# A change to a kernel

A Trainium2 kernel in Tile. Each change is traced through the code before it is run; then its result is given, and at the end why.

## The inputs

From the reference program:

~~~python
D_MODEL = 1024
BATCH = 1
SEQ = 512
DEPTH = 1
ROPE_THETA = 500000.0
EPS = 1e-6
Q_BLOCK = 128
D_FF = 2816
MLA_HEADS = 8
MLA_Q_RANK = 256
MLA_KV_RANK = 128
MLA_NOPE = 64
MLA_ROPE = 32
MLA_V = 64
MLA_WIDTH = MLA_HEADS * MLA_V
DIFF_HEADS = 4
DIFF_HEAD_DIM = 64
DIFF_ROT = DIFF_HEAD_DIM // 4
DIFF_WIDTH = DIFF_HEADS * 2 * DIFF_HEAD_DIM
IN_SPLITS = (MLA_Q_RANK, MLA_KV_RANK, MLA_ROPE, DIFF_WIDTH, DIFF_WIDTH, DIFF_WIDTH, D_MODEL, D_MODEL)
IN_COLS = sum(IN_SPLITS)
kernel_name = "hybrid_mla_diffattn_gated_macaron"
_first_inputs = setup_inputs
_narrow_inputs = setup_inputs
~~~

The reference program's inputs, by name, type and shape:

~~~text
x: float32 [1, 512, 1024]
positions: int32 [1, 512]
ffn1_norm: float32 [1, 1024]
ffn1_w_gate: float32 [1, 1024, 2816]
ffn1_w_up: float32 [1, 1024, 2816]
ffn1_w_down: float32 [1, 2816, 1024]
mix_norm: float32 [1, 1024]
w_in: float32 [1, 1024, 4000]
mla_q_norm: float32 [1, 256]
mla_w_uq: float32 [1, 256, 768]
mla_kv_norm: float32 [1, 128]
mla_w_ukv: float32 [1, 128, 1024]
diff_lam_q1: float32 [1, 64]
diff_lam_k1: float32 [1, 64]
diff_lam_q2: float32 [1, 64]
diff_lam_k2: float32 [1, 64]
diff_subln: float32 [1, 128]
w_proj_mla: float32 [1, 512, 1024]
w_proj_diff: float32 [1, 512, 1024]
w_out: float32 [1, 1024, 1024]
ffn2_norm: float32 [1, 1024]
ffn2_w_gate: float32 [1, 1024, 2816]
ffn2_w_up: float32 [1, 1024, 2816]
ffn2_w_down: float32 [1, 2816, 1024]
final_norm: float32 [1024]
~~~

## The kernel

This version passes the check below.

~~~python
import math
from contextlib import ExitStack
import concourse.bass as bass
import concourse.tile as tile
from concourse import mybir
from concourse._compat import with_exitstack
F32 = mybir.dt.float32
F32R = mybir.dt.float32r
I32 = mybir.dt.int32
AF = mybir.ActivationFunctionType
ALU = mybir.AluOpType
AX = mybir.AxisListType
P = 128
T = 512
NB = T // P
DM = 1024
KT = DM // P
FF = 2816
FT = FF // P
EPS = 1e-6
NH = 8
NOPE = 64
ROPE = 32
VD = 64
DH = 4
HD = 64
ROT = 16
MLA_SCALE = (NOPE + ROPE) ** -0.5
DIFF_SCALE = HD ** -0.5
LAM_INIT = 0.8 - 0.6 * math.exp(-0.3 * 0)
TWO_PI = 2.0 * math.pi
C1 = 6.28125
C2 = TWO_PI - C1
PI_LO = 3.1415925
MAGIC = 12582912.0
RSQRT_MAGIC = float(0x5F3759DF)
BIG = 1e30
BF16 = mybir.dt.bfloat16
EN = mybir.EngineType
WARM = 10
WARM2 = 8
CUT = 448
MLA_LAG = 2
MLA_FILL = (3, 2)
DIFF_FILL = 3
def as_f32(ap):
    return ap.bitcast(F32)
@with_exitstack
def hybrid_layer_kernel(ctx: ExitStack, tc: tile.TileContext, x, positions,
                        ffn1_norm, ffn1_w_gate, ffn1_w_up, ffn1_w_down, mix_norm, w_in,
                        mla_q_norm, mla_w_uq, mla_kv_norm, mla_w_ukv,
                        diff_lam_q1, diff_lam_k1, diff_lam_q2, diff_lam_k2, diff_subln,
                        w_proj_mla, w_proj_diff, w_out,
                        ffn2_norm, ffn2_w_gate, ffn2_w_up, ffn2_w_down, final_norm,
                        rope_const, out):
    nc = tc.nc
    vec, act, pool, pe = nc.vector, nc.scalar, nc.gpsimd, nc.tensor
    const = ctx.enter_context(tc.tile_pool(name="const", bufs=1))
    small = ctx.enter_context(tc.tile_pool(name="small", bufs=4))
    wraw = ctx.enter_context(tc.tile_pool(name="wraw", bufs=2))
    wspl = ctx.enter_context(tc.tile_pool(name="wspl", bufs=3))
    psum = ctx.enter_context(tc.tile_pool(name="psum", bufs=2, space=bass.MemoryType.PSUM))
    BANKS = dict(gb=2, sc=3, tp=2, pv=1)
    def bank(tag="gb"):
        return psum.tile([P, T], F32, name="bank_" + tag, tag=tag, bufs=BANKS[tag])
    ident = const.tile([P, P], F32, name="ident")
    pool.memset(ident, 1.0)
    pool.affine_select(out=ident, in_=ident, compare_op=ALU.is_equal, fill=0.0, base=0,
                       pattern=[[-1, P]], channel_multiplier=1)
    ones = const.tile([P, 1], F32, name="ones")
    pool.memset(ones, 1.0)
    cmask = const.tile([P, T], F32, name="cmask")
    pool.memset(cmask, 0.0)
    pool.affine_select(out=cmask[:, T - P:T], in_=cmask[:, T - P:T], compare_op=ALU.is_ge, fill=-BIG,
                       base=0, pattern=[[-1, P]], channel_multiplier=1)
    def load(view, eng=None):
        _, a, b = view.shape
        t = wraw.tile([P, a, b], F32, name="raw", tag="raw")
        (eng or nc.sync).dma_start(out=t, in_=view)
        return t
    def split(src, eng=None):
        shape = list(src.shape)
        hi = wspl.tile(shape, F32R, name="whi", tag="whi")
        lo = wspl.tile(shape, F32R, name="wlo", tag="wlo")
        act.copy(hi, src)
        (eng or vec).tensor_tensor(out=lo, in0=src, in1=as_f32(hi), op=ALU.subtract)
        return hi, lo
    def kview(w, c0, c1):
        return w[0].rearrange("(a p) n -> p a n", p=P)[:, :, c0:c1]
    def mm3(ps, wh, wl, xh, xl, start, stop):
        pe.matmul(ps, wl, xh, start=start, stop=False)
        pe.matmul(ps, wh, xh, start=False, stop=False)
        pe.matmul(ps, wh, xl, start=False, stop=stop)
    def gemm(ps, whl, sel, xs):
        wh, wl = whl
        n = len(xs)
        for k, (xh, xl) in enumerate(xs):
            mm3(ps, sel(wh, k), sel(wl, k), xh, xl, k == 0, k == n - 1)
    def gemm_steps(ps, whl, sel, xs):
        wh, wl = whl
        n = len(xs)
        for k, (xh, xl) in enumerate(xs):
            mm3(ps, sel(wh, k), sel(wl, k), xh, xl, k == 0, k == n - 1)
            if k < n - 1:
                yield
    def kcols(w, k):
        return w[:, k, :]
    gain_groups = (((ffn1_norm, "ffn1", 8),),
                   ((mix_norm, "mix", 8), (ffn2_norm, "ffn2", 8), (mla_q_norm, "q", 2), (mla_kv_norm, "kv", 1),
                    (diff_subln, "sub", 1)))
    gains = {}
    def load_gains(where, group, eng):
        rows = sum(n for _, _, n in group)
        grow = where.tile([rows, P], F32, name="grow", tag=f"grow{rows}")
        r0 = 0
        for ap, name, n in group:
            eng.dma_start(out=grow[r0:r0 + n, :], in_=ap.rearrange("o (a p) -> (o a) p", p=P))
            r0 += n
        return grow
    def turn_gains(group, grow):
        rows = grow.shape[0]
        gc = const.tile([P, rows], F32, name="gc", tag=f"gc{rows}")
        ps = bank("pv")
        pe.transpose(ps[:, 0:rows], grow, ident[0:rows, 0:rows])
        vec.tensor_copy(gc, ps[:, 0:rows])
        r0 = 0
        for _, name, n in group:
            gains[name] = gc[:, r0:r0 + n]
            r0 += n
    def gain(name, k):
        return gains[name][:, k:k + 1]
    def rsqrt_cols(ssq, inv_n, n, name):
        v = small.tile([P, n], F32, name="rs_v")
        vec.tensor_scalar(out=v, in0=ssq, scalar1=inv_n, scalar2=EPS, op0=ALU.mult, op1=ALU.add)
        i = small.tile([P, n], I32, name="rs_i")
        vec.tensor_scalar(out=i, in0=v.bitcast(I32), scalar1=1, scalar2=None, op0=ALU.logical_shift_right)
        y = small.tile([P, n], F32, name=name, tag="rs_y")
        vec.tensor_scalar(out=y.bitcast(I32), in0=i, scalar1=-1.0, scalar2=RSQRT_MAGIC,
                          op0=ALU.mult, op1=ALU.add)
        h = small.tile([P, n], F32, name="rs_h")
        vec.tensor_scalar(out=h, in0=v, scalar1=-0.5, scalar2=None, op0=ALU.mult)
        for _ in range(3):
            t = small.tile([P, n], F32, name="rs_t")
            vec.tensor_tensor(out=t, in0=y, in1=y, op=ALU.mult)
            vec.tensor_tensor(out=t, in0=t, in1=h, op=ALU.mult)
            vec.scalar_tensor_tensor(out=y, in0=t, scalar=1.5, in1=y, op0=ALU.add, op1=ALU.mult)
        return y
    def bcast_cols(r):
        ps = bank("sc")
        for tb in range(NB):
            pe.matmul(ps[:, tb * P:(tb + 1) * P], r[:, tb:tb + 1].broadcast_to([P, P]), ident,
                      start=True, stop=True)
        return ps
    def ssq_cols(sq):
        ps = bank("sc")
        for tb in range(NB):
            pe.matmul(ps[:, tb:tb + 1], sq[:, tb * P:(tb + 1) * P], ones, start=True, stop=True)
        return ps[:, 0:NB]
    Rb = const.tile([P, T], F32, name="Rb")
    dram = ctx.enter_context(tc.tile_pool(name="dram", bufs=1, space=bass.MemoryType.DRAM))
    x1d = dram.tile([KT, P, T], F32, name="x1d")
    xg_stack = ExitStack()
    xgp = xg_stack.enter_context(tc.tile_pool(name="xgp", bufs=KT))
    ffn1_stack = ExitStack()
    xpool = ffn1_stack.enter_context(tc.tile_pool(name="xpool", bufs=1))
    work = ffn1_stack.enter_context(tc.tile_pool(name="work", bufs=2))
    xt = [xpool.tile([P, T], F32, name=f"xt{k}") for k in range(KT)]
    def gain_split(src, gain):
        xh = xgp.tile([P, T], F32R, name="xh", tag="xh")
        xl = xgp.tile([P, T], F32R, name="xl", tag="xl")
        act.activation(xh, src, AF.Copy, scale=gain)
        vec.scalar_tensor_tensor(out=xl, in0=src, scalar=gain, in1=as_f32(xh), op0=ALU.mult, op1=ALU.subtract)
        return xh, xl
    def set_R(r):
        ps = bcast_cols(r)
        vec.tensor_copy(Rb, ps)
    tbl = ExitStack()
    tcs = tbl.enter_context(tc.tile_pool(name="tcs", bufs=1, side="right"))
    tbl_a = ExitStack()
    tqk = tbl_a.enter_context(tc.tile_pool(name="tqk", bufs=1, side="right"))
    with tc.tile_pool(name="xnat", bufs=1) as xnp:
        xn = xnp.tile([P, NB, DM], F32, name="xn")
        xv = x[0].rearrange("(b p) d -> p b d", p=P)
        grow1 = load_gains(xnp, gain_groups[0], act)
        grow2 = load_gains(xnp, gain_groups[1], pool)
        early = []
        for c in range(4):
            cs = slice(c * 256, (c + 1) * 256)
            nc.sync.dma_start(out=xn[:, :, cs], in_=xv[:, :, cs])
            if c == 0:
                early.append(load(kview(ffn1_w_gate, 0, P)))
        early.append(load(kview(ffn1_w_up, 0, P)))
        warm = xnp.tile([P, T], BF16, name="warm")
        vec.memset(warm, 0.0)
        with tc.manual_schedule(engines={EN.PE, EN.Activation, EN.DVE}):
            ps_first = [bank(), bank()]
            first_w = [[xnp.tile([P, KT, P], F32R, name=f"first_{n}{j}") for n in ("hi", "lo")] for j in range(2)]
            xg = []
            tps = {}
            def keep_warm(n):
                for _ in range(n):
                    pe.matmul(ps_first[1], warm[:, 0:P], warm, start=True, stop=True)
            def turn(*ks):
                for k in ks:
                    ps = tps[k] = bank(("sc", "tp", "sc", "tp", "sc", "pv", "sc", "tp")[k])
                    for tb in range(NB):
                        pe.transpose(ps[:, tb * P:(tb + 1) * P], xn[:, tb, k * P:(k + 1) * P], ident)
            def first_gemm(j, *ks):
                wh, wl = first_w[j]
                for k in ks:
                    mm3(ps_first[j], wh[:, k, :], wl[:, k, :], xg[k][0], xg[k][1], k == 0, k == KT - 1)
            def split_x(*ks):
                for k in ks:
                    xg.append(gain_split(tps[k], gain("ffn1", k)))
            def split_w(j):
                wh, wl = first_w[j]
                for h in range(2):
                    ks = slice(4 * h, 4 * h + 4)
                    act.copy(wh[:, ks, :], early[j][:, ks, :])
                    vec.tensor_tensor(out=wl[:, ks, :], in0=early[j][:, ks, :], in1=as_f32(wh[:, ks, :]),
                                      op=ALU.subtract)
            def keep_x(*ks):
                for k in ks:
                    act.copy(xt[k], tps[k])
            keep_warm(WARM)
            turn(0, 1)
            turn_gains(gain_groups[0], grow1)
            turn(2, 3)
            keep_warm(WARM2)
            split_x(0, 1)
            split_w(0)
            first_gemm(0, 0, 1)
            split_x(2, 3)
            keep_x(0, 1)
            turn(4, 5)
            first_gemm(0, 2, 3)
            split_x(4, 5)
            keep_x(2, 3)
            split_w(1)
            turn(6, 7)
            first_gemm(0, 4, 5)
            split_x(6, 7)
            first_gemm(1, 0, 1, 2, 3)
            keep_x(4, 5, 6, 7)
            first_gemm(0, 6, 7)
            first_gemm(1, 4, 5, 6, 7)
            ssq = small.tile([P, NB], F32, name="ssq0")
            for tb in range(NB):
                junk = xnp.tile([P, DM], F32, name="junk", tag=f"junk{tb % 2}")
                if tb % 2:
                    act.activation(junk, xn[:, tb, :], AF.Square, accum_out=ssq[:, tb:tb + 1])
                else:
                    vec.tensor_tensor_reduce(out=junk, in0=xn[:, tb, :], in1=xn[:, tb, :], scale=1.0, scalar=0.0,
                                             op0=ALU.mult, op1=ALU.add, accum_out=ssq[:, tb:tb + 1])
            turn_gains(gain_groups[1], grow2)
        set_R(rsqrt_cols(ssq, 1.0 / DM, NB, "r0"))
        subg = const.tile([P, 1], F32, name="subg")
        vec.tensor_scalar(out=subg, in0=gain("sub", 0), scalar1=1.0 - LAM_INIT, scalar2=None, op0=ALU.mult)
    def sumsq_add(work, acc, k, src):
        if k == 0:
            vec.tensor_tensor(out=acc, in0=src, in1=src, op=ALU.mult)
        else:
            sq = work.tile([P, T], F32, name="sq", tag="sq")
            act.activation(sq, src, AF.Square)
            vec.tensor_tensor(out=acc, in0=acc, in1=sq, op=ALU.add)
    def ffn_up(work, hp, w_gate, w_up, xg, first=None, extra=None):
        hs = []
        def finish(ps_g, ps_u):
            g = work.tile([P, T], F32, name="g", tag="g")
            u = work.tile([P, T], F32, name="u", tag="u")
            vec.tensor_tensor(out=g, in0=ps_g, in1=Rb, op=ALU.mult)
            act.activation(g, g, AF.Silu)
            vec.tensor_tensor(out=u, in0=ps_u, in1=Rb, op=ALU.mult)
            vec.scalar_tensor_tensor(out=g, in0=g, scalar=0.5, in1=u, op0=ALU.mult, op1=ALU.mult)
            hh = hp.tile([P, T], F32R, name="hh", tag="hh")
            hl = hp.tile([P, T], F32R, name="hl", tag="hl")
            act.copy(hh, g)
            vec.tensor_tensor(out=hl, in0=g, in1=as_f32(hh), op=ALU.subtract)
            hs.append((hh, hl))
        f = 0
        if first is not None:
            finish(*first)
            f = 1
        while f < FT:
            if extra is not None:
                extra(f)
            n = 1 if f % 2 else 2
            raw_g = load(kview(w_gate, f * P, (f + n) * P))
            raw_u = load(kview(w_up, f * P, (f + n) * P))
            for s in range(n):
                ps_g, ps_u = (bank("tp"), bank("sc")) if (f + s) % 2 else (bank(), bank())
                gemm(ps_g, split(raw_g[:, :, s * P:(s + 1) * P]), kcols, xg)
                gemm(ps_u, split(raw_u[:, :, s * P:(s + 1) * P]), kcols, xg)
                finish(ps_g, ps_u)
            f += n
        return hs
    rc = const.tile([P, 20], F32, name="rc")
    pool.dma_start(out=rc, in_=rope_const)
    tables = [(tqk if j < 3 else tcs).tile([P, T], F32, name=f"table{j}") for j in range(5)]
    t_even, t_odd, t_kr, t_cos, t_sin = tables
    def rope_table(f):
        j = f // 2 - 2
        if f % 2 or not 0 <= j < 5:
            return
        c = rc[:, 4 * j:4 * j + 4]
        t = tables[j]
        pos = work.tile([P, T], I32, name="pos", tag="sq")
        pool.dma_start(out=pos, in_=positions[0].partition_broadcast(P))
        a = work.tile([P, T], F32, name="ang", tag="g")
        kk = work.tile([P, T], F32, name="kk", tag="u")
        vec.tensor_copy(a, pos)
        vec.tensor_scalar(out=a, in0=a, scalar1=c[:, 0:1], scalar2=None, op0=ALU.mult)
        vec.tensor_scalar(out=kk, in0=a, scalar1=c[:, 1:2], scalar2=1.0 / TWO_PI, op0=ALU.add, op1=ALU.mult)
        vec.tensor_scalar(out=kk, in0=kk, scalar1=MAGIC, scalar2=None, op0=ALU.add)
        vec.tensor_scalar(out=kk, in0=kk, scalar1=MAGIC, scalar2=None, op0=ALU.subtract)
        vec.scalar_tensor_tensor(out=a, in0=kk, scalar=-C1, in1=a, op0=ALU.mult, op1=ALU.add)
        vec.scalar_tensor_tensor(out=a, in0=kk, scalar=-C2, in1=a, op0=ALU.mult, op1=ALU.add)
        vec.tensor_scalar(out=a, in0=a, scalar1=c[:, 1:2], scalar2=PI_LO, op0=ALU.add, op1=ALU.min)
        vec.tensor_scalar(out=a, in0=a, scalar1=-PI_LO, scalar2=None, op0=ALU.max)
        act.activation(t, a, AF.Sin)
        vec.tensor_scalar(out=t, in0=t, scalar1=c[:, 2:3], scalar2=c[:, 3:4], op0=ALU.mult, op1=ALU.add)
    with tc.tile_pool(name="h1", bufs=FT) as hp:
        hs = ffn_up(work, hp, ffn1_w_gate, ffn1_w_up, xg, ps_first, rope_table)
        xg = []
        acc = work.tile([P, T], F32, name="acc", tag="u")
        wd = ffn1_w_down[0].rearrange("(a p) n -> p a n", p=P)
        for n2 in range(KT // 2):
            pss = [bank(), bank()]
            for f0, f1 in ((0, 8), (8, 16), (16, 22)):
                raw = load(wd[:, f0:f1, n2 * 256:(n2 + 1) * 256])
                for s in range(2):
                    wh, wl = split(raw[:, :, s * P:(s + 1) * P])
                    for f in range(f0, f1):
                        mm3(pss[s], wh[:, f - f0, :], wl[:, f - f0, :], hs[f][0], hs[f][1], f == 0, f == FT - 1)
            for s in range(2):
                k = n2 * 2 + s
                vec.tensor_tensor(out=xt[k], in0=xt[k], in1=pss[s], op=ALU.add)
                pool.dma_start(out=x1d[k], in_=xt[k])
                xg.append(gain_split(xt[k], gain("mix", k)))
                sumsq_add(work, acc, k, xt[k])
    r1 = rsqrt_cols(ssq_cols(acc), 1.0 / DM, NB, "r1")
    r1c = const.tile([P, NB], F32, name="r1c")
    vec.tensor_copy(r1c, r1)
    ffn1_stack.close()
    off = dict(cq=0, ckv=256, kr=384, dq=416, dk=928, dv=1440, gm=1952, gd=2976)
    mix = ExitStack()
    ymp = mix.enter_context(tc.tile_pool(name="ymp", bufs=NH // 2))
    ep = mix.enter_context(tc.tile_pool(name="ep", bufs=3))
    zp = mix.enter_context(tc.tile_pool(name="zp", bufs=2))
    qad = dram.tile([DH, 4, 64, T], F32, name="qad")
    kad = dram.tile([DH, 4, 64, T], F32, name="kad")
    kld = dram.tile([DH, P, T], F32, name="kld")
    gd_ = {nm: dram.tile([KT, P, T], F32, name=f"{nm}_d") for nm in ("gm", "gd")}
    dvd = dram.tile([P, DH, NB, 2, P], F32, name="dvd")
    mla = ExitStack()
    ml = mla.enter_context(tc.tile_pool(name="ml", bufs=1))
    lat = ExitStack()
    lt = lat.enter_context(tc.tile_pool(name="lt", bufs=1))
    tmp_stack = ExitStack()
    tp = tmp_stack.enter_context(tc.tile_pool(name="tp", bufs=1))
    def lat_norm(pss, gname, inv_n, name):
        hls = []
        sqa = ep.tile([P, T], F32, name="lsq", tag="e")
        for j, ps in enumerate(pss):
            z = ep.tile([P, T], F32, name="z", tag="e")
            vec.tensor_tensor(out=z, in0=ps, in1=Rb, op=ALU.mult)
            zh = lt.tile([P, T], F32R, name=f"{name}h{j}")
            zl = lt.tile([P, T], F32R, name=f"{name}l{j}")
            g = gain(gname, j)
            act.activation(zh, z, AF.Copy, scale=g)
            vec.scalar_tensor_tensor(out=zl, in0=z, scalar=g, in1=as_f32(zh), op0=ALU.mult, op1=ALU.subtract)
            hls.append((zh, zl))
            if j == 0:
                act.activation(sqa, z, AF.Square)
            else:
                act.activation(z, z, AF.Square)
                vec.tensor_tensor(out=sqa, in0=sqa, in1=z, op=ALU.add)
        return hls, rsqrt_cols(ssq_cols(sqa), inv_n, NB, f"r_{name}")
    raw = load(kview(w_in, 0, 256))
    ps_cq = [bank(), bank()]
    gemm(ps_cq[0], split(raw[:, :, 0:P]), kcols, xg)
    gemm(ps_cq[1], split(raw[:, :, P:2 * P]), kcols, xg)
    set_R(r1)
    raw = load(kview(w_in, 256, 416))
    ps_ckv = bank("tp")
    gemm(ps_ckv, split(raw[:, :, 0:P]), kcols, xg)
    cq, rq = lat_norm(ps_cq, "q", 1.0 / 256, "cq")
    wkr = tp.tile([P, KT, P], F32R, name="wkr")
    for d, s0, s1 in ((0, 0, 32), (32, 16, 32), (48, 0, 16)):
        n = s1 - s0
        src = raw[:, :, P + s0:P + s1]
        act.copy(wkr[:, :, d:d + n], src)
        vec.tensor_tensor(out=wkr[:, :, 64 + d:64 + d + n], in0=src, in1=as_f32(wkr[:, :, d:d + n]),
                          op=ALU.subtract)
    ps_k = bank("tp")
    for k in range(KT):
        pe.matmul(ps_k, wkr[:, k, :], xg[k][0], start=(k == 0), stop=False)
        pe.matmul(ps_k, wkr[:, k, :], xg[k][1], start=False, stop=(k == KT - 1))
    rq_ps = bcast_cols(rq)
    ckv, rkv = lat_norm([ps_ckv], "kv", 1.0 / 128, "ckv")
    ch, cl = ckv[0]
    for t in (t_even, t_odd):
        vec.tensor_tensor(out=t, in0=t, in1=rq_ps, op=ALU.mult)
    for t in (t_kr, t_cos, t_sin):
        vec.tensor_tensor(out=t, in0=t, in1=Rb, op=ALU.mult)
    rep = tp.tile([P, P], F32, name="rep")
    vec.tensor_copy(rep[:, 0:32], ident[:, 0:32])
    for j in range(1, 4):
        vec.tensor_tensor(out=rep[:, 0:32], in0=rep[:, 0:32], in1=ident[:, 32 * j:32 * j + 32], op=ALU.add)
    for j in range(1, 4):
        vec.tensor_copy(rep[:, 32 * j:32 * j + 32], rep[:, 0:32])
    krt = tp.tile([P, T], F32, name="krt")
    vec.tensor_tensor(out=krt, in0=ps_k, in1=t_kr, op=ALU.mult)
    ps_kr = bank("sc")
    pe.matmul(ps_kr, rep, krt, start=True, stop=True)
    kt_h = [ml.tile([P, T], F32R, name=f"kth{o}") for o in range(2)]
    kt_l = [ml.tile([P, T], F32R, name=f"ktl{o}") for o in range(2)]
    for o in range(2):
        rows = slice(64, 128) if o == 0 else slice(0, 64)
        act.copy(kt_h[o][rows, :], ps_kr[rows, :])
        vec.tensor_tensor(out=kt_l[o][rows, :], in0=ps_kr[rows, :], in1=as_f32(kt_h[o][rows, :]), op=ALU.subtract)
    pss = [bank(t) for t in ("gb", "gb", "tp", "pv")]
    dvv = w_in[0].rearrange("(a p) n -> p a n", p=P)[:, :, off["dv"]:off["dv"] + 512]
    for k4 in range(2):
        raw = load(dvv[:, 4 * k4:4 * k4 + 4, :])
        for k2 in range(2):
            wh, wl = split(raw[:, 2 * k2:2 * k2 + 2, :])
            for kk in range(2):
                k = 4 * k4 + 2 * k2 + kk
                for tb in range(NB):
                    ts = slice(tb * P, (tb + 1) * P)
                    xh, xl = xg[k][0][:, ts], xg[k][1][:, ts]
                    pe.matmul(pss[tb], xh, wl[:, kk, :], start=(k == 0), stop=False)
                    pe.matmul(pss[tb], xh, wh[:, kk, :], start=False, stop=False)
                    pe.matmul(pss[tb], xl, wh[:, kk, :], start=False, stop=(k == KT - 1))
    rkvb = lt.tile([P, T], F32, name="rkvb")
    vec.tensor_copy(rkvb, bcast_cols(rkv))
    lamv = tp.tile([P, 4, HD], F32, name="lamv")
    for j, ap in enumerate((diff_lam_q1, diff_lam_k1, diff_lam_q2, diff_lam_k2)):
        pool.dma_start(out=lamv[:, j, :], in_=ap[0].partition_broadcast(P))
    nlam = const.tile([P, 1], F32, name="nlam")
    lsum = small.tile([P, 2], F32, name="lsum")
    for j in range(2):
        lj = small.tile([P, HD], F32, name="lj", bufs=1)
        vec.tensor_tensor(out=lj, in0=lamv[:, 2 * j, :], in1=lamv[:, 2 * j + 1, :], op=ALU.mult)
        vec.tensor_reduce(out=lsum[:, j:j + 1], in_=lj, axis=AX.X, op=ALU.add)
    act.activation(lsum, lsum, AF.Exp)
    vec.tensor_tensor(out=nlam, in0=lsum[:, 0:1], in1=lsum[:, 1:2], op=ALU.subtract)
    vec.tensor_scalar(out=nlam, in0=nlam, scalar1=-1.0, scalar2=-LAM_INIT, op0=ALU.mult, op1=ALU.add)
    for tb in range(NB):
        vh = zp.tile([P, T], F32R, name="vh", tag="zh")
        vl = zp.tile([P, T], F32R, name="vl", tag="zl")
        act.activation(vh, pss[tb], AF.Copy, scale=r1c[:, tb:tb + 1])
        vec.scalar_tensor_tensor(out=vl, in0=pss[tb], scalar=r1c[:, tb:tb + 1], in1=as_f32(vh),
                                 op0=ALU.mult, op1=ALU.subtract)
        nc.sync.dma_start(out=dvd[:, :, tb, 0, :], in_=as_f32(vh).rearrange("p (h c) -> p h c", c=P))
        nc.sync.dma_start(out=dvd[:, :, tb, 1, :], in_=as_f32(vl).rearrange("p (h c) -> p h c", c=P))
    tmp_stack.close()
    rawq = wraw.tile([P, 2, NH, NOPE + ROPE], F32, name="rawq", tag="raw")
    nc.sync.dma_start(out=rawq, in_=mla_w_uq[0].rearrange("(a p) (h c) -> p a h c", p=P, c=NOPE + ROPE))
    uqh = [wspl.tile([P, NH, P], F32R, name="whi", tag="whi") for _ in range(2)]
    uql = [wspl.tile([P, NH, P], F32R, name="wlo", tag="wlo") for _ in range(2)]
    even = ((0, 0, 96), (96, 80, 96), (112, 64, 80))
    odd = ((64, 0, 64), (32, 64, 96), (0, 80, 96), (16, 64, 80))
    for a in range(2):
        for o, cs in ((0, even), (1, odd)):
            for d, s0, s1 in cs:
                dh = uqh[a][:, o::2, d:d + s1 - s0]
                src = rawq[:, a, o::2, s0:s1]
                act.copy(dh, src)
                vec.tensor_tensor(out=uql[a][:, o::2, d:d + s1 - s0], in0=src, in1=as_f32(dh), op=ALU.subtract)
    qf = []
    for h in range(NH):
        ps = bank(("gb", "sc")[h % 2])
        for a in range(2):
            mm3(ps, uqh[a][:, h, :], uql[a][:, h, :], cq[a][0], cq[a][1], a == 0, a == 1)
        q = ml.tile([P, T], F32, name=f"qf{h}")
        vec.tensor_tensor(out=q, in0=ps, in1=(t_even, t_odd)[h % 2], op=ALU.mult)
        qf.append(q)
    rawkv = wraw.tile([P, NH, P], F32, name="rawkv", tag="raw")
    nc.sync.dma_start(out=rawkv, in_=mla_w_ukv[0].rearrange("p (h c) -> p h c", c=P))
    kvh = wspl.tile([P, 2, NH, NOPE], F32R, name="whi", tag="whi")
    kvl = wspl.tile([P, 2, NH, NOPE], F32R, name="wlo", tag="wlo")
    src = rawkv.rearrange("p h (g c) -> p g h c", g=2)
    act.copy(kvh, src)
    vec.tensor_tensor(out=kvl, in0=src, in1=as_f32(kvh), op=ALU.subtract)
    kf = []
    for pr in range(NH // 2):
        ps = bank(("gb", "sc")[pr % 2])
        sel = slice(2 * pr, 2 * pr + 2)
        mm3(ps, kvh[:, 0, sel, :].rearrange("p h c -> p (h c)"), kvl[:, 0, sel, :].rearrange("p h c -> p (h c)"),
            ch, cl, True, True)
        k = ml.tile([P, T], F32, name=f"kf{pr}")
        vec.tensor_tensor(out=k, in0=ps, in1=rkvb, op=ALU.mult)
        kf.append(k)
    vt = ml.tile([P, NB, NH // 2, 2, P], F32R, name="vt")
    for tb in range(NB):
        ps = bank(("tp", "tp", "pv", "gb")[tb])
        ts = slice(tb * P, (tb + 1) * P)
        pe.matmul(ps, ch[:, ts], kvl[:, 1], start=True, stop=False)
        pe.matmul(ps, ch[:, ts], kvh[:, 1], start=False, stop=False)
        pe.matmul(ps, cl[:, ts], kvh[:, 1], start=False, stop=True)
        pv = ps.rearrange("p (a o c) -> p a o c", o=2, c=VD)
        for o in range(2):
            hi = vt[:, tb, :, o, o * 64:o * 64 + 64]
            lo = vt[:, tb, :, o, 64 - o * 64:128 - o * 64]
            act.activation(hi, pv[:, :, o, :], AF.Copy, scale=rkv[:, tb:tb + 1])
            vec.scalar_tensor_tensor(out=lo, in0=pv[:, :, o, :], scalar=rkv[:, tb:tb + 1], in1=as_f32(hi),
                                     op0=ALU.mult, op1=ALU.subtract)
    lat.close()
    tbl_a.close()
    def softmax_block(ps, i, scale, nmax, den):
        n = (i + 1) * P
        e = ep.tile([P, T], F32, name="e", tag="e")
        vec.tensor_tensor_reduce(out=ps[:, 0:n], in0=ps[:, 0:n], in1=cmask[:, T - n:T], op0=ALU.add, op1=ALU.min,
                                 scale=-scale, scalar=3e38, accum_out=nmax)
        act.activation(e[:, 0:n], ps[:, 0:n], AF.Exp, bias=nmax, scale=-1.0, accum_out=den)
        return e
    def make_gates(nm, n2):
        raw = load(kview(w_in, off[nm] + n2 * 256, off[nm] + (n2 + 1) * 256))
        for s in range(2):
            yield
            ps = bank()
            yield from gemm_steps(ps, split(raw[:, :, s * P:(s + 1) * P], pool if nm == "gm" else vec), kcols, xg)
            g = zp.tile([P, T], F32, name="gate", tag="z")
            vec.tensor_tensor(out=g, in0=ps, in1=Rb, op=ALU.mult)
            act.activation(g, g, AF.Tanh, scale=0.5)
            nc.sync.dma_start(out=gd_[nm][n2 * 2 + s], in_=g)
    sws = [zp.tile([P, T], F32, name=f"sw{j}", bufs=1) for j in range(2)]
    for t in sws:
        pool.memset(t, 0.0)
    def diff_qk(h):
        for j, nm in enumerate(("dq", "dk")):
            yield
            raw = load(kview(w_in, off[nm] + h * P, off[nm] + (h + 1) * P))
            ps = bank()
            yield from gemm_steps(ps, split(raw), kcols, xg)
            zr = zp.tile([P, T], F32, name="zr", bufs=1)
            act.copy(zr, ps)
            sw = sws[j]
            for r in (0, 64):
                nc.sync.dma_start(out=sw[r:r + 8, :], in_=zr[r + 8:r + 16, :])
                nc.sync.dma_start(out=sw[r + 8:r + 16, :], in_=zr[r:r + 8, :])
            z = zp.tile([P, T], F32, name="z")
            vec.tensor_tensor(out=z, in0=ps, in1=t_cos, op=ALU.mult)
            vec.tensor_tensor(out=sw, in0=sw, in1=t_sin, op=ALU.mult)
            vec.tensor_tensor(out=z, in0=z, in1=sw, op=ALU.add)
            zh = zp.tile([P, T], F32R, name="zh", tag="zh")
            zl = zp.tile([P, T], F32R, name="zl", tag="zl")
            act.copy(zh, z)
            vec.tensor_tensor(out=zl, in0=z, in1=as_f32(zh), op=ALU.subtract)
            hi = [as_f32(zh[64 * u:64 * u + 64, :]) for u in range(2)]
            if nm == "dq":
                for u in range(2):
                    nc.sync.dma_start(out=qad[h, 3 * u], in_=hi[u])
                nc.sync.dma_start(out=qad[h, 1:3].rearrange("s r t -> (s r) t"), in_=as_f32(zl))
            else:
                for u in range(4):
                    nc.sync.dma_start(out=kad[h, u], in_=hi[u // 2])
                nc.sync.dma_start(out=kld[h], in_=as_f32(zl))
    jobs = [diff_qk(0), make_gates("gm", 0), diff_qk(1), make_gates("gm", 1), make_gates("gm", 2), make_gates("gm", 3)]
    stream = (u for job in jobs for u in job)
    def fill(n=1):
        for _ in range(n):
            if next(stream, "end") == "end":
                return
    ptp = mla.enter_context(tc.tile_pool(name="ptp", bufs=2))
    ym = []
    qhl, pts, yfs = {}, {}, {}
    def mla_prepare(h):
        pr, o = divmod(h, 2)
        rows = slice(o * 64, o * 64 + 64)
        act.copy(kt_h[o][rows, :], kf[pr][rows, :])
        vec.tensor_tensor(out=kt_l[o][rows, :], in0=kf[pr][rows, :], in1=as_f32(kt_h[o][rows, :]), op=ALU.subtract)
        qh = ptp.tile([P, T], F32R, name="qh", tag="qh")
        ql = ptp.tile([P, T], F32R, name="ql", tag="ql")
        act.copy(qh, qf[h])
        vec.tensor_tensor(out=ql, in0=qf[h], in1=as_f32(qh), op=ALU.subtract)
        qhl[h] = qh, ql
    def mla_scores(h, i):
        o = h % 2
        qh, ql = qhl[h]
        n = (i + 1) * P
        qs = slice(i * P, (i + 1) * P)
        ps = bank("sc")
        mm3(ps[:, 0:n], qh[:, qs], ql[:, qs], kt_h[o][:, 0:n], kt_l[o][:, 0:n], True, True)
        st = small.tile([P, 3], F32, name="st", tag="st", bufs=8)
        e = softmax_block(ps, i, MLA_SCALE, st[:, 0:1], st[:, 1:2])
        vec.reciprocal(st[:, 2:3], st[:, 1:2])
        vec.tensor_scalar(out=e[:, 0:n], in0=e[:, 0:n], scalar1=st[:, 2:3], scalar2=None, op0=ALU.mult)
        return e
    def mla_turn(h, i, e):
        if i == 0:
            pts[h] = [ptp.tile([P, 13, P], F32R, name=n, tag=n) for n in ("pth", "ptl")]
        pth, ptl = pts[h]
        ps = bank("tp")
        for j in range(i + 1):
            pe.transpose(ps[:, j * P:(j + 1) * P], e[:, j * P:(j + 1) * P], ident)
        pv = ps[:, 0:(i + 1) * P].rearrange("p (j c) -> p j c", c=P)
        blocks = slice(i, i + 3 * i + 1, 3)
        act.copy(pth[:, blocks, :], pv)
        vec.tensor_tensor(out=ptl[:, blocks, :], in0=pv, in1=as_f32(pth[:, blocks, :]), op=ALU.subtract)
    def mla_values(h):
        pr, o = divmod(h, 2)
        pth, ptl = pts.pop(h)
        if o == 0:
            yfs[pr] = ptp.tile([P, T], F32, name="yf", tag="yf", bufs=1)
        yf = yfs[pr]
        ps = bank("pv")
        for j in range(NB):
            qs = slice(j * P, T)
            ks = slice(4 * j, 3 * j + NB)
            pe.matmul(ps[:, qs], vt[:, j, pr, o, :], pth[:, ks, :], start=(j == 0), stop=False)
            pe.matmul(ps[:, qs], vt[:, j, pr, o, :], ptl[:, ks, :], start=False, stop=(j == NB - 1))
        hi, lo = slice(o * 64, o * 64 + 64), slice(64 - o * 64, 128 - o * 64)
        act.copy(yf[hi, :], ps[lo, :])
        vec.tensor_tensor(out=yf[hi, :], in0=ps[hi, :], in1=yf[hi, :], op=ALU.add)
        if o:
            yh = ymp.tile([P, T], F32R, name="ymh", tag="ymh")
            yl = ymp.tile([P, T], F32R, name="yml", tag="yml")
            act.copy(yh, yf)
            vec.tensor_tensor(out=yl, in0=yf, in1=as_f32(yh), op=ALU.subtract)
            ym.append((yh, yl))
    steps = [(h, i) for h in range(NH) for i in range(NB)]
    mla_prepare(0)
    es = {}
    for k in range(len(steps) + MLA_LAG + 2):
        if k < len(steps):
            h, i = steps[k]
            es[k] = mla_scores(h, i)
            if i == 1 and h + 1 < NH:
                mla_prepare(h + 1)
        b = k - MLA_LAG
        if 0 <= b < len(steps):
            mla_turn(*steps[b], es.pop(b))
        c = b - 1
        if c >= 0 and c % NB == NB - 1 and c < len(steps):
            mla_values(c // NB)
        fill(MLA_FILL[k % 2])
    mla.close()
    fill(1000)
    gp = mix.enter_context(tc.tile_pool(name="gp", bufs=1))
    df_stack = ExitStack()
    df = df_stack.enter_context(tc.tile_pool(name="df", bufs=2))
    yd = []
    jobs = [diff_qk(2), make_gates("gd", 0), diff_qk(3), make_gates("gd", 1), make_gates("gd", 2), make_gates("gd", 3)]
    stream = (u for job in jobs for u in job)
    heads = {}
    def diff_load(h):
        qa = df.tile([P, 2, T], F32R, name="qa")
        ka = df.tile([P, 2, T], F32R, name="ka")
        kl = df.tile([P, T], F32R, name="kl")
        dv = df.tile([P, NB, 2 * P], F32R, name="dv")
        act.dma_start(out=as_f32(qa), in_=qad[h].rearrange("(s a) r t -> (a r) s t", s=2))
        act.dma_start(out=as_f32(ka), in_=kad[h].rearrange("(s a) r t -> (a r) s t", s=2))
        act.dma_start(out=as_f32(kl), in_=kld[h])
        act.dma_start(out=as_f32(dv), in_=dvd[:, h].rearrange("p b u c -> p b (u c)"))
        heads[h] = qa, ka, kl, dv, df.tile([P, NB, P], F32, name="o4"), small.tile([P, 8, NB], F32, name="hst", bufs=2)
    def diff_scores(h, i):
        qa, ka, kl, _, _, hst = heads[h]
        n = (i + 1) * P
        qs = slice(i * P, (i + 1) * P)
        es = []
        for s in range(2):
            rs = slice(s * 64, s * 64 + 64)
            ps = bank("sc")
            pe.matmul(ps[:, 0:n], qa[:, s, qs], ka[:, s, 0:n], start=True, stop=False)
            pe.matmul(ps[:, 0:n], qa[rs, s, qs], kl[rs, 0:n], start=False, stop=True)
            es.append(softmax_block(ps, i, DIFF_SCALE, hst[:, s, i:i + 1], hst[:, 2 + s, i:i + 1]))
            fill(DIFF_FILL)
        e1, e2 = es
        c = hst[:, 4, i:i + 1]
        vec.reciprocal(c, hst[:, 3, i:i + 1])
        vec.tensor_scalar(out=c, in0=c, scalar1=hst[:, 2, i:i + 1], scalar2=nlam, op0=ALU.mult, op1=ALU.mult)
        vec.scalar_tensor_tensor(out=e1[:, 0:n], in0=e2[:, 0:n], scalar=c, in1=e1[:, 0:n], op0=ALU.mult, op1=ALU.add)
        return e1
    def diff_turn(i, e):
        n = (i + 1) * P
        pt = [df.tile([P, T], F32R, name=f"pt{s}") for s in range(2)]
        ps = bank("tp")
        for j in range(i + 1):
            pe.transpose(ps[:, j * P:(j + 1) * P], e[:, j * P:(j + 1) * P], ident)
        act.copy(pt[0][:, 0:n], ps[:, 0:n])
        vec.tensor_tensor(out=pt[1][:, 0:n], in0=ps[:, 0:n], in1=as_f32(pt[0][:, 0:n]), op=ALU.subtract)
        return pt
    def diff_values(h, i, pt):
        _, _, _, dv, o4, hst = heads[h]
        ps = bank("pv")
        for j in range(i + 1):
            for s in range(2):
                pe.matmul(ps[:, 0:2 * P], pt[s][:, j * P:(j + 1) * P], dv[:, j, :],
                          start=(j == 0 and s == 0), stop=(j == i and s == 1))
        o = o4[:, i, :]
        act.copy(o, ps[:, P:2 * P])
        vec.tensor_tensor(out=o, in0=ps[:, 0:P], in1=o, op=ALU.add)
        osq = df.tile([P, P], F32, name="osq")
        act.activation(osq, o, AF.Square, accum_out=hst[:, 5, i:i + 1])
    def diff_finish(h):
        _, _, _, _, o4, hst = heads.pop(h)
        r1_ = hst[:, 6, :]
        vec.reciprocal(r1_, hst[:, 2, :])
        vec.tensor_tensor(out=hst[:, 7, :], in0=r1_, in1=r1_, op=ALU.mult)
        vec.tensor_tensor(out=hst[:, 7, :], in0=hst[:, 7, :], in1=hst[:, 5, :], op=ALU.mult)
        rn = rsqrt_cols(hst[:, 7, :], 1.0 / (2 * HD), NB, "r_o")
        vec.tensor_tensor(out=rn, in0=rn, in1=r1_, op=ALU.mult)
        for i in range(NB):
            vec.tensor_scalar(out=o4[:, i, :], in0=o4[:, i, :], scalar1=rn[:, i:i + 1], scalar2=None, op0=ALU.mult)
        return o4
    def diff_out(h, o4):
        yps = bank("tp")
        for i in range(NB):
            pe.transpose(yps[:, i * P:(i + 1) * P], o4[:, i, :], ident)
        yh = gp.tile([P, T], F32R, name=f"ydh{h}")
        yl = gp.tile([P, T], F32R, name=f"ydl{h}")
        act.activation(yh, yps, AF.Copy, scale=subg)
        vec.scalar_tensor_tensor(out=yl, in0=yps, scalar=subg, in1=as_f32(yh), op0=ALU.mult, op1=ALU.subtract)
        yd.append((yh, yl))
    diff_load(0)
    steps = [(h, i) for h in range(DH) for i in range(NB)]
    pend = {}
    for k in range(len(steps) + 6):
        if k < len(steps):
            h, i = steps[k]
            if i == 1 and h + 1 < DH:
                diff_load(h + 1)
            pend["e", k] = diff_scores(h, i)
        if 0 <= k - 1 < len(steps):
            pend["pt", k - 1] = diff_turn(steps[k - 1][1], pend.pop(("e", k - 1)))
        if 0 <= k - 2 < len(steps):
            diff_values(*steps[k - 2], pend.pop(("pt", k - 2)))
        h, i = divmod(k - 3, NB)
        if i == NB - 1 and 0 <= h < DH:
            pend["o", h] = diff_finish(h)
        h, i = divmod(k - 5, NB)
        if i == NB - 1 and 0 <= h < DH:
            diff_out(h, pend.pop(("o", h)))
    fill(1000)
    sums = [gp.tile([P, T], F32, name=f"sum{n}") for n in range(KT)]
    def project(wp, ys, nm, n2):
        raw = load(kview(wp, n2 * 256, (n2 + 1) * 256))
        for s in range(2):
            ps = bank()
            gemm(ps, split(raw[:, :, s * P:(s + 1) * P]), kcols, ys)
            n = n2 * 2 + s
            g = gp.tile([P, T], F32, name="gate", bufs=3)
            act.dma_start(out=g, in_=gd_[nm][n])
            if nm == "gm":
                vec.scalar_tensor_tensor(out=sums[n], in0=g, scalar=1.0, in1=ps, op0=ALU.add, op1=ALU.mult)
            else:
                vec.scalar_tensor_tensor(out=g, in0=g, scalar=1.0, in1=ps, op0=ALU.add, op1=ALU.mult)
                vec.tensor_tensor(out=sums[n], in0=sums[n], in1=g, op=ALU.add)
    for n2 in range(KT // 2):
        project(w_proj_mla, ym, "gm", n2)
    df_stack.close()
    tbl.close()
    mg = []
    mgs = ExitStack()
    x2p = ctx.enter_context(tc.tile_pool(name="x2p", bufs=1, side="right"))
    x2n = x2p.tile([P, NB, DM], F32, name="x2n")
    mgp = mgs.enter_context(tc.tile_pool(name="mgp", bufs=KT, side="right"))
    for n2 in range(KT // 2):
        project(w_proj_diff, yd, "gd", n2)
        for n in (2 * n2, 2 * n2 + 1):
            g = sums[n]
            mh = mgp.tile([P, T], F32R, name="mh")
            ml_ = mgp.tile([P, T], F32R, name="ml")
            act.copy(mh, g)
            vec.tensor_tensor(out=ml_, in0=g, in1=as_f32(mh), op=ALU.subtract)
            mg.append((mh, ml_))
    mix.close()
    xr = mgs.enter_context(tc.tile_pool(name="xr", bufs=3))
    acc = xr.tile([P, T], F32, name="acc2", bufs=1)
    xg = []
    for n2 in range(KT // 2):
        raw = load(kview(w_out, n2 * 256, (n2 + 1) * 256))
        for s in range(2):
            k = n2 * 2 + s
            xk = xr.tile([P, T], F32, name="xk")
            act.dma_start(out=xk, in_=x1d[k])
            ps = bank()
            gemm(ps, split(raw[:, :, s * P:(s + 1) * P]), kcols, mg)
            vec.scalar_tensor_tensor(out=xk, in0=ps, scalar=0.5, in1=xk, op0=ALU.mult, op1=ALU.add)
            xg.append(gain_split(xk, gain("ffn2", k)))
            sumsq_add(xr, acc, k, xk)
            ps = bank("tp")
            for tb in range(NB):
                pe.transpose(ps[:, tb * P:(tb + 1) * P], xk[:, tb * P:(tb + 1) * P], ident)
            act.copy(x2n[:, :, k * P:(k + 1) * P], ps.rearrange("p (b c) -> p b c", c=P))
    set_R(rsqrt_cols(ssq_cols(acc), 1.0 / DM, NB, "r2"))
    mgs.close()
    hp = ctx.enter_context(tc.tile_pool(name="h2", bufs=FT, side="right"))
    wk = ExitStack()
    hs = ffn_up(wk.enter_context(tc.tile_pool(name="work2", bufs=2)), hp, ffn2_w_gate, ffn2_w_up, xg)
    wk.close()
    xg_stack.close()
    fin = ctx.enter_context(tc.tile_pool(name="fin", bufs=1))
    gfin = fin.tile([P, DM], F32, name="gfin")
    pool.dma_start(out=gfin, in_=final_norm.partition_broadcast(P))
    wd = ffn2_w_down[0].rearrange("(a p) n -> p a n", p=P)
    pss = [[bank(a), bank(b)] for a, b in (("sc", "sc"), ("sc", "tp"), ("tp", "pv"), ("gb", "gb"))]
    def down(tb, f, wh, wl, c0, c1):
        hh, hl = hs[f]
        ts, cs = slice(tb * P, (tb + 1) * P), slice(c0, c1)
        ps = pss[tb][c0 // T][:, c0 % T:(c1 - 1) % T + 1]
        first = f == 0 and c0 % T == 0
        pe.matmul(ps, hh[:, ts], wl[:, cs], start=first, stop=False)
        pe.matmul(ps, hh[:, ts], wh[:, cs], start=False, stop=False)
        pe.matmul(ps, hl[:, ts], wh[:, cs], start=False, stop=(f == FT - 1))
    NLAST = 4
    last = []
    for f2 in range(FT // 2):
        raw = load(wd[:, 2 * f2:2 * f2 + 2, :])
        for s in range(2):
            f = 2 * f2 + s
            if f < FT - NLAST:
                wh, wl = split(raw[:, s, :])
                for tb in range(NB):
                    down(tb, f, wh, wl, 0, T)
                    down(tb, f, wh, wl, T, DM)
            else:
                wh = fin.tile([P, DM], F32R, name=f"lwh{f}")
                wl = fin.tile([P, DM], F32R, name=f"lwl{f}")
                act.copy(wh, raw[:, s, :])
                vec.tensor_tensor(out=wl, in0=raw[:, s, :], in1=as_f32(wh), op=ALU.subtract)
                last.append((f, wh, wl))
    gx = fin.tile([P, DM], F32, name="gx")
    eps = fin.tile([P, 1], F32, name="eps")
    pool.memset(eps, EPS)
    for tb in range(NB):
        xo = x2n[:, tb, :]
        end = tb == NB - 1
        m0, m1, v, hv, sd, y, t = [fin.tile([P, 1], F32, name=f"fs{j}", bufs=2) for j in range(7)]
        for j, m in enumerate((m0, m1)):
            cs = slice(j * T, (j + 1) * T)
            for f, wh, wl in last:
                down(tb, f, wh, wl, j * T, (j + 1) * T)
            vec.tensor_tensor(out=xo[:, cs], in0=xo[:, cs], in1=pss[tb][j], op=ALU.add)
            junk = fin.tile([P, T], F32, name="junk", bufs=2)
            act.activation(junk, xo[:, cs], AF.Square, accum_out=m)
            if end:
                (pool if j else vec).tensor_tensor(out=gx[:, cs], in0=xo[:, cs], in1=gfin[:, cs], op=ALU.mult)
            if j == 0:
                act.activation(m0, m0, AF.Identity, scale=1.0 / DM, bias=eps)
        act.activation(sd, m1, AF.Sqrt, scale=1.0 / DM, bias=m0)
        vec.tensor_scalar(out=v, in0=m1, scalar1=1.0 / DM, scalar2=m0, op0=ALU.mult, op1=ALU.add)
        vec.reciprocal(y, sd)
        vec.tensor_scalar(out=hv, in0=v, scalar1=-0.5, scalar2=None, op0=ALU.mult)
        vec.tensor_scalar(out=t, in0=y, scalar1=y, scalar2=hv, op0=ALU.mult, op1=ALU.mult)
        vec.tensor_scalar(out=y, in0=t, scalar1=1.5, scalar2=y, op0=ALU.add, op1=ALU.mult)
        rows = slice(tb * P, (tb + 1) * P)
        if end:
            act.activation(xo[:, 0:CUT], gx[:, 0:CUT], AF.Copy, scale=y)
            vec.tensor_scalar(out=xo[:, CUT:], in0=gx[:, CUT:], scalar1=y, scalar2=None, op0=ALU.mult)
            act.dma_start(out=out[0, rows, 0:CUT], in_=xo[:, 0:CUT])
            nc.sync.dma_start(out=out[0, rows, CUT:], in_=xo[:, CUT:])
        else:
            act.activation(xo, xo, AF.Copy, scale=y)
            pool.tensor_tensor(out=xo, in0=xo, in1=gfin, op=ALU.mult)
            nc.sync.dma_start(out=out[0, rows, :], in_=xo)
_INS = ['x', 'positions', 'ffn1_norm', 'ffn1_w_gate', 'ffn1_w_up', 'ffn1_w_down', 'mix_norm', 'w_in',
        'mla_q_norm', 'mla_w_uq', 'mla_kv_norm', 'mla_w_ukv', 'diff_lam_q1', 'diff_lam_k1', 'diff_lam_q2',
        'diff_lam_k2', 'diff_subln', 'w_proj_mla', 'w_proj_diff', 'w_out', 'ffn2_norm', 'ffn2_w_gate',
        'ffn2_w_up', 'ffn2_w_down', 'final_norm']
_OUTS = [((1, T, DM), 'float32')]
def _rope_const():
    import numpy as np
    def freqs(rot):
        return np.power(5e5, -2.0 * np.arange(rot // 2) / rot)
    def rows(kinds):
        c = np.zeros((P, 4), np.float64)
        c[:, 3] = 0.0
        for p, (kind, f) in enumerate(kinds):
            if kind == "one":
                c[p] = (0, 0, 0, 1)
            elif kind == "zero":
                c[p] = (0, 0, 0, 0)
            elif kind == "cos":
                c[p] = (f, math.pi / 2, 1, 0)
            else:
                c[p] = (f, 0, 1, 0)
        return c
    f32_, f16_ = freqs(ROPE), freqs(ROT)
    one = [("one", 0)]
    cos32 = [("cos", f) for f in f32_] * 2
    sin32 = [("sin", -f) for f in f32_] + [("sin", f) for f in f32_]
    dcos = [("cos", f) for f in f16_] * 2 + one * (HD - ROT)
    dsin = [("sin", -f) for f in f16_] + [("sin", f) for f in f16_] + [("zero", 0)] * (HD - ROT)
    ts = (one * 64 + cos32 + sin32, sin32 + cos32 + one * 64, (cos32 + sin32) * 2, dcos * 2, dsin * 2)
    return np.ascontiguousarray(np.concatenate([rows(t) for t in ts], axis=1).astype(np.float32))
def kernel(**inputs):
    import numpy as _np
    import concourse.bacc as _bacc
    import concourse.tile as _tile
    from concourse.bass_utils import run_bass_kernel_spmd as _run
    nc = _bacc.Bacc("TRN2", target_bir_lowering=False, num_devices=1)
    arrays, args = {}, []
    feeds = [(n, _np.ascontiguousarray(inputs[n])) for n in _INS] + [("rope_const", _rope_const())]
    for name, a in feeds:
        arrays[f"in_{name}_dram"] = a
        args.append(nc.dram_tensor(f"in_{name}_dram", a.shape, mybir.dt.from_np(a.dtype), kind="ExternalInput").ap())
    for i, (shape, dtype) in enumerate(_OUTS):
        dt = mybir.dt.from_np(_np.dtype(dtype))
        args.append(nc.dram_tensor(f"out_{i}_dram", shape, dt, kind="ExternalOutput").ap())
    with _tile.TileContext(nc) as tc:
        hybrid_layer_kernel(tc, *args)
    r = _run(nc, [arrays], core_ids=[0])
    return r.results[0]["out_0_dram"]
~~~

## The check

Each version is built for the chip and then run in the instruction-level simulator with its race detector on. The run must end, and the outputs must be finite and agree with the reference within bounds. A version can fail by a data race, a semaphore race, a deadlock, NaN or inf, wrong values, a read of memory that it has not written, or a refusal by the build. The simulator fills memory that was never written with NaN and refuses most reads of bytes that still belong to an earlier tile. Tile gives a tile its slot at its first write; tiles of one tag take their slots in the order in which the code first writes them, while other ready work may be reordered; a deadlock over slots is found when the kernel is built.

## Change 1, to the kernel above

~~~diff
--- before.py
+++ after.py
@@ -42,7 +42,7 @@
 CUT = 448
 MLA_LAG = 2
 MLA_FILL = (3, 2)
-DIFF_FILL = 3
+DIFF_FILL = 2
 def as_f32(ap):
     return ap.bitcast(F32)
 @with_exitstack
~~~

### Trace

1. The diff has one hunk: `DIFF_FILL = 3` becomes `DIFF_FILL = 2`. The constant is read only in `diff_scores`, at `fill(DIFF_FILL)`, once per `s`. It changes how many generator units of `stream` are pulled between score blocks of the differential heads. Touched indirectly: tag `gb` (2 banks), tags `raw`, `whi`, `wlo`, `z`, `zh`, `zl`, `zr`, and the DRAM tiles `qad`, `kad`, `kld`, `gd_`.

2. Which data must the stream produce before a reader is traced? In the second phase the jobs are `diff_qk(2), make_gates("gd", 0), diff_qk(3), make_gates("gd", 1), ...`. Heads 0 and 1 come from the first list, drained by `fill(1000)` after `mla.close()`. `diff_load(h + 1)` runs at `i == 1`, before `diff_scores(h, 1)`. So `diff_load(2)` runs at k = 5 and `diff_load(3)` at k = 9.

3. Units per job. `diff_qk` yields once per `j` before its load, then `gemm_steps` over 8 entries yields 7 times (`if k < n - 1`). That is 8 yields per `j`, 16 per job; the tail after the last yield runs on the next pull. `make_gates` also gives 1 + 7 per `s`, 16 per job. `next(stream)` returns one yield each.

4. When does `diff_qk(2)` finish? Its last writes, to `kad[2]` and `kld[2]`, follow its 16th yield, hence run on the 17th pull. Each `diff_scores` pulls 2 × 2 = 4 units now, 6 before. At k = 5, `diff_load(2)` comes before `diff_scores` of step 5, so steps 0 to 4 have pulled 5 × 4 = 20. 20 ≥ 17, so all writes of `qad[2]`, `kad[2]`, `kld[2]` are traced before the read. This closes for head 2 with 3 to spare.

5. When does `diff_qk(3)` finish? Before it stand 16 yields of `diff_qk(2)` and 16 of `make_gates("gd", 0)`, so its own yields are pulls 33 to 48, and its final tail runs on pull 49. `diff_load(3)` at k = 9 (h = 2, i = 1) comes after steps 0 to 8, which pull 9 × 4 = 36 units. With the old constant the count was 9 × 6 = 54 ≥ 49. Now 36 < 49.

6. What has run after 36 pulls? Pull 33 is the first yield of `diff_qk(3)`, for "dq"; pulls 34 to 36 emit the load, `split` and the first three `mm3` groups. The lines `nc.sync.dma_start(out=qad[h, 3 * u], ...)`, `kad[h, u]` and `kld[h]` for h = 3 are not yet written at all. `diff_load(3)` issues `act.dma_start(out=as_f32(qa), in_=qad[h]...)`, with the matching reads of `kad[3]` and `kld[3]`, against DRAM rows that nothing has written.

7. Does another write fill those rows? `qad`, `kad` and `kld` are written only in `diff_qk(h)`, indexed by `h`. Heads 0, 1 and 2 write other slices. `dvd[:, 3]` was written earlier for all heads, so only `dv` is good. Could Tile place the later writes first? Dependencies follow traced order: a read traced before a write becomes a write-after-read, so the write waits for the read. The scheduler cannot turn it round into a read-after-write.

8. How does the read surface? These are pool tiles in the `dram` pool with `bufs=1`. The tiles as a whole were first written by `diff_qk(0)`, and the build has no missing allocation. The region `[3]` stays unwritten. The simulator fills never-written memory with NaN, so `qa`, `ka` and `kl` receive NaN, and the scores of head 3 at k = 12 consume them. Whether the report is of the unwritten read or of a NaN met on the way depends on the simulator's handling: the stated rule is a fill with NaN, with refusal stated only for bytes still belonging to an earlier tile. Here the DRAM bytes belong to the live tile, so refusal under that rule does not apply, and the NaN travels first into SBUF.

9. Other effects. `gb` is used by one generator at a time in this phase (`bank()` in `diff_qk` and `make_gates`), while the scores use `sc`, so no bank order changes. The remaining units are drained by `fill(1000)` before `project`, so the `gd_` gates are still written before their reads. Tags `zh` and `zl` rotate as before. No slot cycle appears: the late writes of `qad[3]` wait only for the loads into `qa`, whose slots free from head 1's last uses, which precede.

10. Weighing: head 3's loads precede their writers on every schedule, 36 pulls against 49 needed. No race is left, since the read and the later write are ordered. The values read were never written; the fill makes them NaN, which is met when the DMA or its consumers are checked. A report as non-finite data ranks first, and an uninitialised-read report ranks close behind.

Verdict before the run: it produces NaN or inf (chance of passing: 3 in 100).

### Result

The version produced NaN or inf.

~~~text
NonfiniteError: qad_2671 has 131072 nan elements, 100%
~~~

## Trying a fix

Steps 5 and 6 found this. The message's 131072 elements are one head of `qad`, 4 x 64 x 512, all unwritten: head 3, whose writers need pull 49 against 36. Taking `diff_qk(3)` second in the list ends it on pull 33 and keeps `DIFF_FILL = 2`.

~~~diff
--- before.py
+++ after.py
@@ -644,5 +644,5 @@
     df = df_stack.enter_context(tc.tile_pool(name="df", bufs=2))
     yd = []
-    jobs = [diff_qk(2), make_gates("gd", 0), diff_qk(3), make_gates("gd", 1), make_gates("gd", 2), make_gates("gd", 3)]
+    jobs = [diff_qk(2), diff_qk(3), make_gates("gd", 0), make_gates("gd", 1), make_gates("gd", 2), make_gates("gd", 3)]
     stream = (u for job in jobs for u in job)
     heads = {}
~~~

Head 2 is complete on pull 17 of 20 and head 3 on pull 33 of 36, so both loads follow their writes. All `gd` gates are drained by `fill(1000)` before `project` reads them. Tile shapes and pools are unchanged. The remaining risk is slot order: two `diff_qk` jobs now follow directly on `sws`, `zr`, `zh` and `zl`, but each reuse waits only for uses written earlier, so a deadlock is unlikely. Chance of passing: 93 in 100.

The patched version passed the check.

The run confirms that the order `diff_qk(2)`, `diff_qk(3)` cures the fault with `DIFF_FILL = 2` kept; it was not run on a chip. It gives up the gate job between the two heads and leaves three pulls to spare at each load. Pulling 13 more units of `stream` before `diff_load(3)` would also mend it.

## Why change 1 failed

The rule that decides the case is that every producer must be traced before its reader, since Tile takes dependencies in the order in which the code is traced; the NaN fill is a stated rule of the check. Before the change only the pull count that `DIFF_FILL = 3` and the order of `jobs` gave protected these lines: nothing ties `diff_load` to the progress of `stream`.

On a chip (not run) the DMA would load whatever that DRAM held, because the write is traced after the read, so head 3 would be wrong there too.

The trace in hindsight. Steps 3, 5 and 6 decided it, and their counts hold. For `qad` alone the bound is pull 41, also above 36; `kad` and `kld` need pull 49.

Step 8 is false in "the NaN travels first into SBUF": the message names `qad`, the DRAM tile, so the source was found non-finite.

The doubt in steps 8 and 10 between a NaN report and an unwritten-read report is settled: it is a non-finite report. Step 8's choice rested on the fill rule, not on a printed line of the checker. Step 9 named no second fault, and the patched version showed none.

To carry over. When a change alters how many generator units are pulled per step, the order of the jobs or the place of a load, count the pulls made before each load of generator-written DRAM and compare them with the pull that traces its last write.
